# A change to a kernel

A Trainium2 kernel in raw Bass. Each change is traced through the code before it is run; then its result is given, and at the end why.

## The inputs

From the reference program:

~~~python
D_MODEL = 1024
BATCH = 1
SEQ = 256
DEPTH = 2
N_MEM = 256
ATT_GROUPS = ((128, 1), (512, 4), (2048, 16))
N_ATT_GROUPS = len(ATT_GROUPS)
ATT_HEADS = 4
ATT_HEAD_DIM = 128
ATT_WIDTH = ATT_HEADS * ATT_HEAD_DIM
Q_BLOCK = 128
HGRN_EXPAND = 128
HGRN_WIDTH = D_MODEL
HGRN_HEADS = HGRN_WIDTH // HGRN_EXPAND
HGRN_CHUNK = 64
D_FF = 2816
X_HEADS = 4
X_HEAD_DIM = D_MODEL // X_HEADS
ROPE_THETA = 10000.0
EPS = 1e-6
IN_SIZES = (N_ATT_GROUPS * ATT_WIDTH,) * 3 + (HGRN_WIDTH,) * 4 + (D_MODEL,) * 2
N_IN = sum(IN_SIZES)
HEAD_DIM = 64
D_MIX = D_MODEL
N_HEADS_A = 4
N_HEADS_B = 4
N_HEADS_C = D_MIX // HEAD_DIM - N_HEADS_A - N_HEADS_B
ROPE_DIM = HEAD_DIM // 4
ROPE_THETA_2 = 500000.0
MOBA_BLOCK = 256
MOBA_TOPK = 3
DSA_TOPK = 256
IDX_HEADS = 8
IDX_DIM = 64
N_MOD = 9
RMS_EPS = 1e-6
NEG = -1e30
D_IN = sum(SPLIT_SIZES)
_drawn_inputs = setup_inputs
def setup_inputs(seed=0):
    out = dict(first_inputs(seed))
    for name, value in second_inputs(seed + 1).items():
        if name != "x":
            out[name + "_2"] = value
    return out
def setup_inputs(seed=0):
    import zlib
    import numpy as np
    out = dict(_drawn_inputs(seed))
    spreads = {}
    factors = {'ffn1_norm': 3.086,
     'hgrn_head_norm': 4.608,
     'xattn_norm': 8.0,
     'mem_norm': 7.478,
     'ffn2_norm': 3.87,
     'qk_g_2': 8.0,
     'out_g_2': 4.01}
    for name, (base, spread) in spreads.items():
        noise = np.random.default_rng([zlib.crc32(name.encode()), seed]).standard_normal(out[name].shape)
        drawn = base * np.exp(spread * noise) if base else spread * noise
        out[name] = __import__('jax').numpy.asarray(drawn.astype(out[name].dtype))
    for name, factor in factors.items():
        out[name] = (out[name] * factor).astype(out[name].dtype)
    return out
~~~

## The kernel

This version passes the check below. Parts that the changes do not touch are left out, as marked.

~~~python
from contextlib import ExitStack
import numpy as np
import concourse.bass as bass
from concourse import mybir
F32 = mybir.dt.float32
F32R = mybir.dt.float32r
BF16 = mybir.dt.bfloat16
I32 = mybir.dt.int32
U8 = mybir.dt.uint8
ACT = mybir.ActivationFunctionType
ALU = mybir.AluOpType
AX = mybir.AxisListType
P = 128
T = 256
D = 1024
KD = D // P
DEPTH = 2
D_FF = 2816
CHUNKS = D_FF // T
EPS = 1e-6
GROUPS = ((128, 1), (512, 4), (2048, 16))
NG = len(GROUPS)
HEADS = 4
DH = 128
# ... lines 25 to 28 left out
RING = 4
# ... lines 30 to 52 left out
PER_FFN = CHUNKS
ADA_SLOTS = 4 * DEPTH * PER_FFN
MODS = 9 * KD
# ... lines 56 to 74 left out
VEC_FIN = VEC_LB + DEPTH * KD
VEC_C = VEC_FIN + KD
VEC_INV = VEC_C + KD
VEC_W = VEC_INV + 1
# ... lines 79 to 84 left out
C_SIN = C_COS + T
C_W = C_SIN + T
C_NEXT = C_W - C_OWN
LEVELS = 8
# ... lines 89 to 96 left out
def program(nc, x_t, mem_t, pos, stream, ada, vec, con, lmask, out):
    with ExitStack() as ctx:
        def sb(name, shape, dt=F32):
            return ctx.enter_context(nc.sbuf_tensor(name, shape, dt))
# ... lines 101 to 108 left out
        mem = sb("mem", [P, KD, T])
        qk_at = (nc.sbuf_base + 31) // 32 * 32
        qk = sb("qk", [P, 24, T])
        val = sb("val", [P, 2, NG * HEADS * DH])
# ... lines 113 to 121 left out
        e_buf = [sb("e0", [P, KD, T]), sb("e1", [P, KD, T])]
# ... lines 123 to 130 left out
        pos_i = at("pos_i", [P, T], qk_at, I32)
# ... lines 132 to 141 left out
        con_sb = sb("con_sb", [P, C_W])
        vec_sb = sb("vec_sb", [P, VEC_W])
        lm = sb("lm", [P, LEVELS, P], U8)
        cos1 = sb("cos1", [P, T])
        sin1 = sb("sin1", [P, T])
        rstd = sb("rstd", [P, T])
# ... lines 148 to 154 stand in the diff
        small2 = sb("small2", [P, 2 * IDX])
        one = sb("one", [P, 1])
        eps = sb("eps", [P, 1])
        silu_c = sb("silu_c", [P, KD])
        zeros = sb("zeros", [P, 512], BF16)
        ada_odd = val[:].rearrange("p a v -> p (a v)")[:, PER_FFN * T:(PER_FFN + 1) * T]
        ada_acc = val[:].rearrange("p a v -> p (a v)")[:, 0:PER_FFN * T].rearrange("p (u n) -> p u n", n=T)
        ps = ctx.enter_context(nc.psum_tensor("ps", [P, 8, 512], F32))
        def C(at, n):
            return con_sb[:, at:at + n]
# ... lines 165 to 167 left out
        first = sem("tile_done")
        s = {"tile_done": first}
        for name in (
            "dve_chain", "act_chain", "pool_chain", "w_hi_ready", "w_lo_ready", "merged_hi", "mem_hi_ready", "att_hi_ready", "o_hi_ready", "silu_done", "hidden_step", "prod_done", "x_ready", "sq_ready",
            "ss_ready", "var_ready", "rstd_ready", "h_ready", "evac_done", "forget_exp", "forget_ready", "log_ready",
            "cumsum_ready", "decay_arg", "decay_exp", "e_ready", "level_done", "level_used", "a_zeroed", "rot_done",
            "rot_scaled", "rope_done", "o_done", "o_copied", "o_ss", "o_var", "o_rstd", "o_ready", "scores_done",
            "scores_read", "max_ready", "exp_ready", "probs_ready", "pt_done", "pt_ready", "pv_done",
# ... lines 176 to 182 stand in the diff
        layer_sems = range(min(nums), max(nums) + 1)
        S = type("S", (), s)
        def slot_wait(eng, l, block, p):
# ... lines 186 to 188 left out
            else:
                before = l * (16 * USES_2[j]) + 16 * (DEPTH * USES_1[j] + p // RING + 1)
# ... lines 191 to 198 left out
        def low(dve, block, p):
# ... lines 200 to 202 left out
            nc.vector.tensor_tensor(ring_lo[:, p % RING, :], ring[:, p % RING, :],
                                    w_hi[:, p % HIGHS, :].bitcast(F32), ALU.subtract).then_inc(S.w_lo_ready, 1)
        def triple(out, w, x, start, stop, group=False):
# ... lines 206 to 211 left out
        def both(pair, k, a=0, b=T):
            return pair[0][:, k, a:b], pair[1][:, k, a:b]
        def project(pe, p, bank, src, second=None):
# ... lines 215 to 229 left out
        def stream_in(sp, l, tiles, base, last_layer):
            full = tiles // RING
            with sp.Fori(1, full) as g:
                for j in range(RING):
                    sp.wait_ge(S.tile_done, g * RING + (j - RING + 1))
                    sp.dma_start(ring[:, j, :], tile_at(g * RING + l * tiles + (base + j))).then_inc(loaded[j], 16)
            for p in range(full * RING, tiles):
                sp.wait_ge(S.tile_done, p - RING + 1)
                sp.dma_start(ring[:, p % RING, :], tile_at(l * tiles + (base + p))).then_inc(loaded[p % RING], 16)
            def ahead(l):
                for j in range(RING):
                    last = (tiles - 1 - j) // RING * RING + j
                    sp.wait_ge(S.tile_done, last + 1)
                    sp.dma_start(ring[:, j, :], tile_at(l * tiles + (base + tiles + j))).then_inc(loaded[j], 16)
            if last_layer:
                assert DEPTH == 2
                with sp.If(l < DEPTH - 1):
# ... lines 247 to 249 left out
        def tile_at(i):
            return stream[bass.ds(i, 1)].rearrange("o p n -> p (o n)")
        h2 = (h_hi, h_lo)
        def norm_act(act, chain, n, x_count, sq, src=x, between=None):
            for half in range(2):
                if x_count:
                    act.wait_ge(S.x_ready, x_count)
                nc.scalar.activation(sq[:, 4 * half:4 * half + 4, :], src[:, 4 * half:4 * half + 4, :],
# ... lines 258 to 263 stand in the diff
        def norm_pe(pe, n, sq):
            for k in range(KD):
# ... lines 266 to 269 left out
        def refine(chain, r, v):
            chain(nc.vector.scalar_tensor_tensor(out=v, in0=r, scalar=-0.5, in1=v, op0=ALU.mult, op1=ALU.mult))
            chain(nc.vector.tensor_tensor(v, v, r, ALU.mult))
            chain(nc.vector.scalar_tensor_tensor(out=r, in0=v, scalar=1.5, in1=r, op0=ALU.add, op1=ALU.mult))
        def rstd_dve(dve, chain, n):
            dve.wait_ge(S.ss_ready, n + 1)
            nc.vector.tensor_scalar(var[:], ps[:, 0, 0:T], 1.0 / D, EPS, ALU.mult, ALU.add).then_inc(S.var_ready, 1)
            dve.wait_ge(S.rstd_ready, n + 1)
            refine(chain, rstd[:], var[:])
        def norm_dve(dve, chain, n, x_count, gain, shift=None, stats=True, between=None):
            dst = e_buf[1]
            if x_count:
                dve.wait_ge(S.x_ready, x_count)
            for k in range(KD):
                ins = nc.vector.tensor_scalar(dst[:, k, :], x[:, k, :], gain[:, k:k + 1], None, ALU.mult)
            chain(ins)
            if between:
                between()
            if stats:
                rstd_dve(dve, chain, n)
            for half in range(2):
                part = dst[:, 4 * half:4 * half + 4, :]
                ins = nc.vector.tensor_tensor(part, part, rstd[:].unsqueeze(1).broadcast_to([P, 4, T]), ALU.mult)
                if shift is not None:
                    chain(ins)
                    for k in range(4 * half, 4 * half + 4):
                        ins = nc.vector.tensor_scalar(dst[:, k, :], dst[:, k, :], shift[:, k:k + 1], None, ALU.add)
                chain(ins)
                top, low_part = (b[:, 4 * half:4 * half + 4, :] for b in h2)
                chain(nc.vector.tensor_copy(top, part))
                nc.vector.tensor_tensor(low_part, part, top.bitcast(F32), ALU.subtract).then_inc(S.h_ready, 1)
# ... lines 301 to 306 stand in the diff
                        for k in range(KD):
                            if inputs and which == 0 and a == 0 and k == KD // 2:
                                pe.wait_ge(S.h_ready, inputs)
                            mm = triple(ps[:, 2 * which + i % 2, a * T:(a + 1) * T],
                                        weights(p0 + t + which, k * T + a * P, k * T + (a + 1) * P),
# ... lines 312 to 330 left out
        def ada_pool(pool, l, first, done, free):
            for i in range(PER_FFN):
                if i < 2:
                    free(i)
                else:
                    pool.wait_ge(S.ada_done, done + i - 1)
                pool.dma_start(e_buf[(i + 1) % 2][:].rearrange("p k t -> p (k t)"),
                               ada[bass.ds(l * (2 * PER_FFN) + (first + i), 1)].rearrange("o p n -> p (o n)")
                               ).then_inc(ada_loaded[(i + done) % 2], 16)
        def ada_product(dve, l, layers, done, i):
            w, sums = e_buf[(i + 1) % 2], (ada_acc[:, i, :], ada_odd)
            dve.wait_ge(ada_loaded[(i + done) % 2], l * (16 * PER_FFN) + 16 * (layers * PER_FFN + (done + i) // 2 + 1))
            for k in range(KD):
                c = silu_c[:, k:k + 1]
                if k < 2:
                    ins = nc.vector.tensor_scalar(sums[k], w[:, k, :], c, None, ALU.mult)
                else:
                    dve.wait_ge(S.ada_step, KD * (done + i) + k - 1)
                    ins = nc.vector.scalar_tensor_tensor(out=sums[k % 2], in0=w[:, k, :], scalar=c, in1=sums[k % 2],
                                                         op0=ALU.mult, op1=ALU.add)
# ... lines 351 to 367 stand in the diff
                if t == 0 or (t % 3 == 2 and t < FFN_TILES - 1):
                    i = (t + 1) // 3
                    nc.scalar.activation(g_f[:, i % 2, :], ps[:, i % 2, :], ACT.Silu).then_inc(S.silu_done, 1)
                high(act, l, block, p0 + t + HIGHS)
        def ffn_dve(dve, l, layers, block, p0, f):
            def gated(i, t):
# ... lines 374 to 381 left out
                nc.vector.tensor_tensor(g_lo[:, b, :], g_f[:, b, :], g_hi[:, b, :].bitcast(F32),
                                        ALU.subtract).then_inc(S.prod_done, 1)
# ... lines 384 to 395 left out
        def residual(dve, p_last, bank, scale, then=None):
            for b in range(4):
                dve.wait_ge(S.tile_done, p_last(b) + 1)
                if isinstance(scale, float):
                    part = x[:, 2 * b:2 * b + 2, :].rearrange("p k t -> p (k t)")
                    nc.vector.scalar_tensor_tensor(out=part, in0=ps[:, bank + b, :], scalar=scale, in1=part,
                                                   op0=ALU.mult, op1=ALU.add).then_inc(S.x_ready, 1)
                else:
                    for k in (2 * b, 2 * b + 1):
                        ins = nc.vector.scalar_tensor_tensor(
                            out=x[:, k, :], in0=ps[:, bank + b, (k % 2) * T:(k % 2 + 1) * T],
                            scalar=scale[:, k:k + 1], in1=x[:, k, :], op0=ALU.mult, op1=ALU.add)
                    ins.then_inc(S.x_ready, 1)
                if then:
                    then(b)
# ... lines 411 to 465 stand in the diff
                whole = 1.5 * 2.0 ** 23
                c1 = 6.28125
                c2 = float(np.float32(np.round((TWO_PI - c1) * 2.0 ** 21) / 2.0 ** 21))
                c3 = TWO_PI - c1 - c2
                for table, quarter in ((sin1, 0.0), (cos1, 0.25)):
                    chain(nc.vector.tensor_scalar(turn, ang, 1 / TWO_PI, quarter, ALU.mult, ALU.add))
                    chain(nc.vector.tensor_scalar(turn, turn, whole, None, ALU.add))
                    chain(nc.vector.tensor_scalar(turn, turn, whole, None, ALU.subtract))
                    chain(nc.vector.scalar_tensor_tensor(out=table[:], in0=turn, scalar=-c1, in1=ang,
                                                         op0=ALU.mult, op1=ALU.add))
                    for c in (c2, c3):
                        chain(nc.vector.scalar_tensor_tensor(out=table[:], in0=turn, scalar=-c, in1=table[:],
                                                             op0=ALU.mult, op1=ALU.add))
                    chain(nc.vector.tensor_scalar(table[:], table[:], quarter * TWO_PI, None, ALU.add))
# ... lines 480 to 485 stand in the diff
        hq_flat = hq[:].rearrange("p k t -> p (k t)")
        hi_flat = hi[:].rearrange("p a v -> p (a v)")
        def halves(buf, half):
            v = buf[:].rearrange("p k (g two c) -> p (k g) two c", two=2, c=half)
# ... lines 490 to 499 stand in the diff
                    pe.wait_ge(S.evac_done, n - 2)
# ... lines 501 to 507 left out
            def level(i):
                if i < LEVELS:
                    pe.wait_ge(S.e_ready, i + 1)
                sta, mov = (e_buf[i % 2], e_buf[i % 2]) if i < LEVELS else (hk, hq)
# ... lines 512 to 540 left out
            for hd in range(HG):
                if hd % 4 == 0:
                    pe.wait_ge(S.level_used, 2 * LEVELS + hd // 4 + 1)
# ... lines 544 to 683 left out
            for b in range(4):
                project(pe, X_O + b, 4 + b, h2)
# ... lines 686 to 692 stand in the diff
            norm_act(act, chain, 0, 0, e_buf[0], between=lambda: high(act, l, 1, FFN_A))
            for j in range(1, HIGHS):
                high(act, l, 1, FFN_A + j)
            ffn_act(act, l, 1, FFN_A, 0)
            act.wait_ge(S.ada_done, PER_FFN)
# ... lines 698 to 705 left out
            for n in range(4):
                evac(M_F + n, hk[:, 2 * n:2 * n + 2, :], n % 3, ACT.Exp, -1.0)
# ... lines 708 to 713 stand in the diff
                evac(M_I + n, hi[:, :, n * T:(n + 1) * T], (8 + n) % 3)
            def decay(i):
                act.wait_ge(S.decay_arg, i + 1)
                nc.scalar.activation(e_buf[i % 2][:], e_buf[i % 2][:], ACT.Exp).then_inc(S.decay_exp, 1)
            for i in range(LEVELS + 1):
                if i < LEVELS:
                    decay(i)
                for n in (2 * i, 2 * i + 1):
                    dst = qk[:, 2 * n:2 * n + 2, :] if n < 12 else val[:, :, (n - 12) * T:(n - 11) * T]
                    evac(M_QK + n, dst, (12 + n) % 3)
            def gate(n):
                if n < 4:
                    if n == 0:
                        act.wait_ge(S.e_ready, LEVELS)
                    evac(M_OG + n, hb[:, 2 * n:2 * n + 2, :], n % 2, ACT.Silu)
                else:
                    buf = e_buf[0] if n >= 8 else e_buf[1]
                    if n == 4:
                        act.wait_ge(S.level_done, 2 * LEVELS)
# ... lines 733 to 735 left out
            for g in range(2):
                act.wait_ge(S.o_done, g + 1)
                act.wait_ge(S.level_done, 2 * LEVELS + 2)
                part = ps[:, 4 + 2 * g:6 + 2 * g, :].rearrange("p b (a t) -> p (b a) t", a=2)
                nc.scalar.activation(hk[:, 4 * g:4 * g + 4, :], part, ACT.Copy)
# ... lines 741 to 746 stand in the diff
            gate(4)
            def exps(hd):
                act.wait_ge(S.max_ready, hd + 1)
                p = prob[hd % 2]
                nc.scalar.activation(p[:, 0:3 * P], p[:, 0:3 * P], ACT.Exp, bias=small[:, 0:1],
                                     accum_out=small[:, 2:3])
                nc.scalar.activation(p[:, 3 * P:], p[:, 3 * P:], ACT.Exp, bias=small[:, 1:2],
# ... lines 754 to 775 left out
            act.wait_ge(S.vec_ready, 1)
# ... lines 777 to 838 left out
        def one_dve(dve, l):
            chain = Chain(dve, S.dve_chain)
            dve.sem_inc(S.prod_done, 2)
            chain(nc.vector.tensor_copy(v_now[:, 0:V1_W], vec_sb[:, bass.ds(l * V1_W + VEC_1, V1_W)]))
            chain(nc.vector.tensor_copy(lb_now[:, 1, :], lb[:].rearrange("p l k -> p (l k)")[:, bass.ds(l * KD, KD)]))
            nc.vector.tensor_scalar(lb_now[:, 0, :], lb_now[:, 1, :], -1.0, 1.0, ALU.mult, ALU.add)
            nc.vector.memset(small[:, 15:16], 0.0).then_inc(S.vec_ready, 1)
            norm_dve(dve, chain, 0, 0, v_now[:, V1_FFN1:V1_FFN1 + KD],
# ... lines 847 to 856 stand in the diff
            chain(nc.vector.tensor_scalar(hk[:], hk[:], 1.0, None, ALU.add))
            for hd in range(HG):
                ins = nc.vector.reciprocal(hk[:, hd, :], hk[:, hd, :])
# ... lines 860 to 865 left out
            for hd in range(HG):
                ins = nc.vector.tensor_scalar(hk[:, hd, :], hk[:, hd, :], lb_now[:, 0, hd:hd + 1],
                                              lb_now[:, 1, hd:hd + 1], ALU.mult, ALU.add)
# ... lines 869 to 877 left out
            nc.vector.tensor_tensor_scan(b_flat, keep, b_flat, 0.0, ALU.mult, ALU.add).then_inc(S.cumsum_ready, 1)
            dve.wait_ge(S.cumsum_ready, 1)
            def args(i):
# ... lines 881 to 887 left out
                if half == 2 * RUN:
# ... lines 889 to 895 left out
                    nc.vector.tensor_tensor(e[:, :, 0, :], e[:, :, 0, :], end[1], ALU.add).then_inc(S.decay_arg, 1)
# ... lines 897 to 899 left out
                if half == RUN:
                    nc.vector.tensor_copy(hi_, b_hi).then_inc(S.decay_arg, 1)
                else:
                    nc.vector.tensor_tensor(hi_, b_hi, mid, ALU.subtract).then_inc(S.decay_arg, 1)
            def factors(i):
# ... lines 905 to 907 left out
                dve.wait_ge(S.decay_exp, i + 1)
# ... lines 909 to 954 left out
            nc.vector.tensor_scalar(hq_flat, ps[:, 4:8, :].rearrange("p b t -> p (b t)"), 1.0 / P, EPS,
                                    ALU.mult, ALU.add).then_inc(S.o_var, 1)
# ... lines 957 to 968 left out
            def o_split():
                chain(nc.vector.tensor_copy(o_hi[:], hk[:]))
                nc.vector.tensor_tensor(o_lo[:], hk[:], o_hi[:].bitcast(F32), ALU.subtract).then_inc(S.o_ready, 1)
            def att_low(hd):
                dve.wait_ge(S.att_hi_ready, hd + 1)
                nc.vector.tensor_tensor(att_lo[:, hd, :], ps[:, 7, (hd % 2) * T:(hd % 2 + 1) * T],
                                        att_hi[:, hd, :].bitcast(F32), ALU.subtract).then_inc(S.att_ready, 1)
# ... lines 976 to 1005 left out
            for hd in range(HEADS):
                parts = ((ps[:, 4, 0:3 * P], 0, 3 * P),
# ... lines 1008 to 1027 left out
            for b in range(4):
                dve.wait_ge(S.tile_done, M_YB + b + 1)
                part = e_buf[0][:, 2 * b:2 * b + 2, :].rearrange("p k t -> p (k t)")
                nc.vector.scalar_tensor_tensor(out=part, in0=part, scalar=1.0, in1=ps[:, 4 + b, :],
                                               op0=ALU.add, op1=ALU.mult).then_inc(S.yb_used, 1)
                low(dve, 1, M_YB + b + HIGHS)
            dve.wait_ge(S.yb_used, 4)
            for j in range(2):
                dve.wait_ge(S.tile_done, M_YA + j + 1)
                part = e_buf[1][:, 4 * j:4 * j + 4, :].rearrange("p k t -> p (k t)")
                nc.vector.scalar_tensor_tensor(out=part, in0=part, scalar=1.0,
                                               in1=ps[:, 2 * j:2 * j + 2, :].rearrange("p b t -> p (b t)"),
                                               op0=ALU.add, op1=ALU.mult).then_inc(S.ya_used, 1)
                dve.wait_ge(S.ya_used, 2 * j + 1)
                nc.vector.tensor_tensor(part, part, e_buf[0][:, 4 * j:4 * j + 4, :].rearrange("p k t -> p (k t)"),
                                        ALU.add).then_inc(S.ya_used, 1)
                low(dve, 1, M_YA + j + HIGHS)
            for j in range(2):
                dve.wait_ge(S.merged_hi, j + 1)
                nc.vector.tensor_tensor(h_lo[:, 4 * j:4 * j + 4, :], e_buf[1][:, 4 * j:4 * j + 4, :],
                                        h_hi[:, 4 * j:4 * j + 4, :].bitcast(F32), ALU.subtract).then_inc(S.merged, 1)
# ... lines 1049 to 1064 left out
            def x_low(hd):
                dve.wait_ge(S.att_hi_ready, HEADS + hd + 1)
                nc.vector.tensor_tensor(h_lo[:, 2 * hd:2 * hd + 2, :], ps[:, hd, :].rearrange("p (a t) -> p a t", a=2),
                                        h_hi[:, 2 * hd:2 * hd + 2, :].bitcast(F32),
                                        ALU.subtract).then_inc(S.att_ready, 1)
# ... lines 1070 to 1078 left out
            x_low(HEADS - 1)
            residual(dve, lambda b: X_O + b, 4, 1.0, lambda b: low(dve, 1, X_O + b + HIGHS))
# ... lines 1081 to 1087 stand in the diff
            def free_b(i):
                pool.wait_ge(S.h_ready, 8) if i == 0 else pool.wait_ge(S.ss_ready, 4)
# ... lines 1090 to 1092 left out
            for n in range(12):
# ... lines 1094 to 1097 left out
                nc.gpsimd.tensor_tensor(rope_a[:], part, cos1[:].unsqueeze(1).broadcast_to([P, 2, T]),
# ... lines 1099 to 1101 left out
                nc.gpsimd.tensor_tensor(part, rope_a[:], rope_b[:], ALU.add).then_inc(S.rope_done, 1)
# ... lines 1103 to 1121 left out
        with nc.Block() as block:
            @block.sync
            def _(sp):
                sp.dma_start(con_sb[:, C_OWN:C_W], con[:, C_OWN + C_NEXT:C_W + C_NEXT]).then_inc(S.load, 16)
                sp.wait_ge(S.load, 16)
# ... lines 1127 to 1153 left out
        def unit_cols(qt, i):
            n = P * (qt + 1)
# ... lines 1156 to 1165 stand in the diff
                if n >= 3:
                    pe.wait_ge(S.evac_done, n - 2)
                if n == 5:
                    pe.wait_ge(S.wi_ready, 2)
# ... lines 1170 to 1205 left out
            mm.then_inc(S.wi_ready, 1)
# ... lines 1207 to 1249 left out
            def sums(c):
                pe.wait_ge(S.l_ready, c + 1)
                if c >= 1:
                    pe.wait_ge(S.arg_ready, c)
# ... lines 1254 to 1258 left out
                nc.tensor.matmul(ps[:, 2, T:3 * P], C(C_TRI, P), ll[:, T:3 * P], start=True, stop=True,
                                 skip_group_check=True).then_inc(S.cum_done, 1)
            def weigh(n, w, v, bank, ready, used, done):
# ... lines 1262 to 1267 left out
                nc.tensor.matmul(ps[r, bank, P:T], val[:, 1, v:v + HD], w[:, T:3 * P], start=False, stop=True,
                                 skip_group_check=True).then_inc(done, 1)
# ... lines 1270 to 1288 left out
            pe.wait_ge(S.arg_ready, HEADS_2)
            pe.wait_ge(S.o_ready, 1)
            for b in range(4):
                project(pe, Z_O + b, b, h2, (S.o_ready, 2) if b == 0 else None)
# ... lines 1293 to 1299 stand in the diff
                    pe.wait_ge(S.sq_ready, 5 + k // 4 + 1)
                mm = nc.tensor.matmul(ps[:, 0, 0:T], ones, e_buf[0][:, k, :], start=(k == 0), stop=(k == KD - 1))
            mm.then_inc(S.ss_ready, 1)
        def two_act(act, l):
            chain = Chain(act, S.act_chain)
            act.sem_inc(S.silu_done, 2)
            norm_act(act, chain, 0, 0, e_buf[0], between=lambda: high(act, l, 2, FFN_C))
# ... lines 1307 to 1309 left out
            act.wait_ge(S.ada_done, PER_FFN)
            norm_act(act, chain, 1, 4, e_buf[0])
            def evac(n):
# ... lines 1313 to 1326 left out
                elif n < 11:
                    nc.scalar.activation(val[:, :, (n - 7) * T:(n - 6) * T], src, ACT.Copy).then_inc(S.evac_done, 1)
# ... lines 1329 to 1332 left out
            def head_rstd(j):
                i = j - NORMED
                act.wait_ge(S.head_var, i + 1)
# ... lines 1336 to 1341 stand in the diff
            nc.scalar.activation(w_idx[:].rearrange("p (t n) -> p t n", t=2),
                                 ps[:, 2, T:2 * T].rearrange("p (t n) -> p t n", t=2)[:, :, HD:HD + IDX],
                                 ACT.Copy).then_inc(S.wi_ready, 1)
# ... lines 1345 to 1364 left out
            def softplus(c):
                act.wait_ge(S.zm_ready, c + 1)
                if c >= 2:
                    act.wait_ge(S.l_ready, c - 1)
                zm, sp_ = st[:, c % 2, :], st[:, 2 + c % 2, :]
                chain(nc.scalar.activation(sp_, zm, ACT.Abs))
                chain(nc.scalar.activation(sp_, sp_, ACT.Exp, scale=-1.0))
                nc.scalar.activation(sp_, sp_, ACT.Ln, bias=one[:]).then_inc(S.soft_ready, 1)
            def after(i):
# ... lines 1374 to 1377 left out
                act.wait_ge(S.arg_ready, i + 1)
                nc.scalar.activation(st[:, 6 + i % 2, :], st[:, 6 + i % 2, :], ACT.Exp).then_inc(S.a_ready, 1)
                if i % 2:
                    act.wait_ge(S.pv_done, i + 1)
# ... lines 1382 to 1387 stand in the diff
                    softplus(n)
                if n >= 1:
# ... lines 1390 to 1395 left out
            nc.scalar.activation(e_buf[1][:], e_buf[1][:], ACT.Exp, scale=-0.5).then_inc(S.o_rstd, 1)
# ... lines 1397 to 1401 left out
        def two_dve(dve, l):
            chain = Chain(dve, S.dve_chain)
            dve.sem_inc(S.prod_done, 2)
            chain(nc.vector.tensor_copy(v_now[:], vec_sb[:, bass.ds(l * V2_W + VEC_2, V2_W)]))
# ... lines 1406 to 1432 stand in the diff
            def rope(j):
                at, n = ropes[j]
                r = HD if n == 1 else P
                if j >= NORMED:
# ... lines 1437 to 1439 left out
                    nc.vector.tensor_scalar(vv, ps[:, 3, :], 1.0 / HD, EPS, ALU.mult, ALU.add).then_inc(S.head_var, 1)
# ... lines 1441 to 1461 left out
            dve.wait_ge(S.wi_ready, 2)
# ... lines 1463 to 1496 left out
            def soften(n):
# ... lines 1498 to 1502 left out
                nc.vector.scalar_tensor_tensor(out=p[:, 0:3 * P], in0=ps[:, 4 + n % 2, 0:3 * P], scalar=HD ** -0.5,
                                               in1=mask, op0=ALU.mult, op1=ALU.add).then_inc(S.scores_read, 1)
# ... lines 1505 to 1515 left out
            for n in range(HEADS_2 + 1):
                if n < HEADS_2:
                    soften(n)
                    dve.wait_ge(S.z_done, n + 1)
                    nc.vector.scalar_tensor_tensor(out=st[:, n % 2, :], in0=ps[:, n % 2, 0:3 * P], scalar=HD ** -0.5,
                                                   in1=C(C_M3, 3 * P), op0=ALU.mult,
                                                   op1=ALU.add).then_inc(S.zm_ready, 1)
                    normalise(n)
                    dve.wait_ge(S.soft_ready, n + 1)
                    if n >= 2:
                        dve.wait_ge(S.cum_done, n - 1)
                    nc.vector.scalar_tensor_tensor(out=st[:, 4 + n % 2, :], in0=st[:, n % 2, :], scalar=0.0,
                                                   in1=st[:, 2 + n % 2, :], op0=ALU.max,
                                                   op1=ALU.add).then_inc(S.l_ready, 1)
                if n >= 1:
                    i = n - 1
                    dve.wait_ge(S.cum_done, i + 1)
                    if i >= 2:
                        dve.wait_ge(S.o_done, i - 1)
                    nc.vector.tensor_tensor(st[:, 6 + i % 2, :], st[:, i % 2, :], ps[:, 2, 0:3 * P],
                                            ALU.subtract).then_inc(S.arg_ready, 1)
            vv, rr = (e[:].rearrange("p k t -> p (k t)") for e in e_buf)
            dve.wait_ge(S.o_ss, 1)
            nc.vector.tensor_scalar(vv, ps[:, 4:8, :].rearrange("p b t -> p (b t)"), 1.0 / HD, EPS,
                                    ALU.mult, ALU.add).then_inc(S.o_var, 1)
            dve.wait_ge(S.o_rstd, 1)
            refine(chain, rr, vv)
            for half in range(2):
# ... lines 1544 to 1548 left out
                part, top, low_part = (b[:, 4 * half:4 * half + 4, :] for b in (hk, h_hi, h_lo))
                chain(nc.vector.tensor_copy(top, part))
                nc.vector.tensor_tensor(low_part, part, top.bitcast(F32), ALU.subtract).then_inc(S.o_ready, 1)
            residual(dve, lambda b: Z_O + b, 0, parts[5], lambda b: low(dve, 2, Z_O + b + HIGHS))
# ... lines 1553 to 1559 stand in the diff
            def free_d(i):
                pool.wait_ge(S.h_ready, 6) if i == 0 else pool.wait_ge(S.ss_ready, 3)
            ada_pool(pool, l, 2 * DEPTH * PER_FFN, 0, free_c)
            for j, (at, n) in enumerate(ropes):
# ... lines 1564 to 1576 left out
                nc.gpsimd.tensor_tensor(part, rope_a[0:r, 0:n, :], rope_b[0:r, 0:n, :],
                                        ALU.add).then_inc(S.rope_done, 1)
# ... lines 1579 to 1597 left out
        with nc.Block() as block:
            @block.sync
            def _(sp):
                sp.dma_start(out.rearrange("(k p) t -> p k t", p=P), x[:]).then_inc(S.store, 16)
                sp.wait_ge(S.store, 16)
def constants():
# ... lines 1604 to 1637 left out
    lm = np.zeros((P, LEVELS, P), np.float32)
# ... lines 1639 to 1708 left out
def kernel(**inputs):
# ... lines 1710 to 1717 left out
    con, lm = constants()
# ... lines 1719 to 1723 left out
        "pos": np.ascontiguousarray(a["positions"]), "stream": np.stack(tiles), "ada": mods, "vec": vectors(a),
# ... lines 1725 to 1733 left out
~~~

## The check

Each version is built for the chip and then run in the instruction-level simulator with its race detector on. The run must end, and the outputs must be finite and agree with the reference within bounds. A version can fail by a data race, a semaphore race, a deadlock, NaN or inf, wrong values, a read of memory that it has not written, or a refusal by the build. The simulator fills memory that was never written with NaN and refuses most reads of bytes that still belong to an earlier tile.

## Change 1, to the kernel above

~~~diff
--- before.py
+++ after.py
@@ -148,7 +148,7 @@
         var = sb("var", [P, T])
         v_now = sb("v_now", [P, V2_W])
         mod = sb("mod", [P, MODS])
-        mod_sum = sb("mod_sum", [P, 2 * ADA_SLOTS])
+        mod_sum = sb("mod_sum", [P, 2 * PER_FFN + 2 * ADA_SLOTS])
         lb = sb("lb", [P, DEPTH, KD])
         lb_now = sb("lb_now", [P, 2, KD])
         small = sb("small", [P, 16])
@@ -176,7 +176,7 @@
             "att_ready", "yb_used", "ya_used", "merged", "mem_ready", "store", "load", "vec_ready",
             "ada_step", "ada_done", "ada_summed", "mod_ready", "head_sq", "head_ss", "head_var", "head_rs", "head_ready", "ki_ready",
             "logit_done", "relu_ready", "relu_used", "mask_ready", "z_done", "zm_ready", "soft_ready",
-            "l_ready", "cum_done", "arg_ready", "a_ready", "wi_ready", "last",
+            "l_ready", "mem_loaded", "con_loaded", "x_loaded", "lm_loaded", "cum_done", "arg_ready", "a_ready", "wi_ready", "last",
         ):
             s[name] = sem(name)
         nums = [v.num for v in s.values()]
@@ -258,6 +258,7 @@
                                      ACT.Square).then_inc(S.sq_ready, 1)
             if between:
                 between()
+            nc.scalar.preload_act_table_set("natural_log_exp_and_others")
             act.wait_ge(S.var_ready, n + 1)
             chain(nc.scalar.activation(rstd[:], var[:], ACT.Ln))
             nc.scalar.activation(rstd[:], rstd[:], ACT.Exp, scale=-0.5).then_inc(S.rstd_ready, 1)
@@ -301,6 +302,8 @@
         def ffn_pe(pe, p0, f, n):
             def gate_up(i, t, inputs=None):
                 for which, done in ((0, S.silu_done), (1, S.prod_done)):
+                    if f == 0 and i == 1 and which == 1:
+                        pe.wait_ge(S.mod_ready, 1)
                     pe.wait_ge(done, i + (CHUNKS * f + 1))
                     pe.wait_ge(S.w_lo_ready, p0 + t + which + 1)
                     for a in range(2):
@@ -351,17 +354,17 @@
                 ins.then_inc(S.ada_step, 1)
             dve.wait_ge(S.ada_step, KD * (done + i) + KD)
             nc.vector.tensor_tensor(sums[0], sums[0], sums[1], ALU.add).then_inc(S.ada_done, 1)
-        def ada_pe(pe, done):
-            pe.wait_ge(S.ada_done, done + PER_FFN)
+        def ada_pe(pe):
             for i in range(PER_FFN):
                 for n in range(2):
-                    mm = nc.tensor.matmul(ps[:, 1, 2 * i + n:2 * i + n + 1], ada_acc[:, i, n * P:(n + 1) * P],
+                    mm = nc.tensor.matmul(ps[:, 3, 2 * i + n:2 * i + n + 1], ada_acc[:, i, n * P:(n + 1) * P],
                                           ones[:, 0:1], start=True, stop=True)
             mm.then_inc(S.ada_summed, 1)
-        def ada_dve(dve, l, chain, first, n):
+        def ada_dve(dve, l, group, n):
             dve.wait_ge(S.ada_summed, n)
-            chain(nc.vector.tensor_copy(mod_sum[:, bass.ds(l * (4 * PER_FFN) + 2 * first, 2 * PER_FFN)],
-                                        ps[:, 1, 0:2 * PER_FFN]))
+            nc.vector.tensor_copy(mod_sum[:, bass.ds(l * (4 * PER_FFN) + 2 * PER_FFN * group, 2 * PER_FFN)],
+                                  ps[:, 3, 0:2 * PER_FFN]).then_inc(S.mod_ready, 1)
+            dve.wait_ge(S.mod_ready, n)
         def ffn_act(act, l, block, p0, f):
             for t in range(FFN_TILES):
                 act.wait_ge(S.tile_done, p0 + t + 1)
@@ -411,55 +414,49 @@
         with nc.Block() as block:
             @block.sync
             def _(sp):
-                sp.dma_start(con_sb[:], con[:, 0:C_W]).then_inc(S.load, 16)
+                sp.dma_start(pos_i[:], pos.broadcast_to([P, T])).then_inc(S.load, 16)
                 sp.dma_start(vec_sb[:], vec).then_inc(S.load, 16)
-                sp.dma_start(pos_i[:], pos.broadcast_to([P, T])).then_inc(S.load, 16)
-                sp.dma_start(e_buf[1][:].rearrange("p k t -> p (k t)")[:, 0:LEVELS * P], lmask).then_inc(S.load, 16)
-                sp.dma_start(mem[:], mem_t.rearrange("(k p) t -> p k t", p=P)).then_inc(S.load, 16)
-                sp.dma_start(x[:], x_t.rearrange("(k p) t -> p k t", p=P)).then_inc(S.load, 16)
+                sp.dma_start(mem[:], mem_t.rearrange("(k p) t -> p k t", p=P)).then_inc(S.mem_loaded, 16)
+                sp.dma_start(con_sb[:], con[:, 0:C_W]).then_inc(S.con_loaded, 16)
+                sp.dma_start(x[:], x_t.rearrange("(k p) t -> p k t", p=P)).then_inc(S.x_loaded, 16)
+                sp.dma_start(e_buf[1][:].rearrange("p k t -> p (k t)")[:, 0:LEVELS * P], lmask).then_inc(S.lm_loaded, 16)
                 for j in range(RING):
                     sp.dma_start(ring[:, j, :], stream[j]).then_inc(loaded[j], 16)
-                sp.wait_ge(S.load, 96)
+                sp.wait_ge(S.con_loaded, 16)
+                sp.wait_ge(S.x_loaded, 16)
             @block.gpsimd
             def _(pool):
                 nc.gpsimd.memset(zeros[:], 0.0)
                 nc.gpsimd.memset(one[:], 1.0)
                 nc.gpsimd.memset(eps[:], EPS).then_inc(S.vec_ready, 1)
+                nc.gpsimd.memset(val[:], 0.0).then_inc(S.vec_ready, 1)
             @block.tensor
             def _(pe):
+                pe.wait_ge(S.con_loaded, 16)
                 norm_pe(pe, 0, e_buf[0])
             @block.scalar
             def _(act):
                 chain = Chain(act, S.act_chain)
-                act.wait_ge(S.load, 96)
                 act.wait_ge(S.vec_ready, 1)
+                act.wait_ge(S.decay_arg, 1)
+                nc.scalar.preload_act_table_set("natural_log_exp_and_others")
+                nc.scalar.activation(lb[:], lb[:], ACT.Exp).then_inc(S.decay_exp, 1)
+                act.wait_ge(S.mem_loaded, 16)
                 norm_act(act, chain, 0, 0, e_buf[0], mem)
-                act.wait_ge(S.decay_arg, 1)
-                nc.scalar.activation(lb[:], lb[:], ACT.Exp).then_inc(S.decay_exp, 1)
+                act.wait_ge(S.load, 32)
+                nc.scalar.activation(silu_c[:], vec_sb[:, VEC_C:VEC_C + KD], ACT.Silu)
                 act.wait_ge(S.rot_scaled, 1)
                 nc.scalar.activation(sin1[:], sin1[:], ACT.Sin)
                 nc.scalar.activation(cos1[:], cos1[:], ACT.Sin)
-                nc.scalar.activation(silu_c[:], vec_sb[:, VEC_C:VEC_C + KD], ACT.Silu)
             @block.vector
             def _(dve):
                 chain = Chain(dve, S.dve_chain)
-                dve.wait_ge(S.load, 96)
-                nc.vector.tensor_copy(lm[:].rearrange("p a b -> p (a b)"),
-                                      e_buf[1][:].rearrange("p k t -> p (k t)")[:, 0:LEVELS * P])
-                rstd_dve(dve, chain, 0)
-                nc.vector.tensor_tensor(mem[:], mem[:], rstd[:].unsqueeze(1).broadcast_to([P, KD, T]), ALU.mult)
+                dve.wait_ge(S.load, 32)
                 lbv = vec_sb[:, VEC_LB:VEC_LB + DEPTH * KD].rearrange("p (l k) -> p l k", l=DEPTH)
                 top = small[:, 0:KD]
                 chain(nc.vector.tensor_tensor(top, lbv[:, 0, :], lbv[:, 1, :], ALU.max))
                 nc.vector.tensor_tensor(lb[:], lbv, top.unsqueeze(1).broadcast_to([P, DEPTH, KD]),
                                         ALU.subtract).then_inc(S.decay_arg, 1)
-                dve.wait_ge(S.decay_exp, 1)
-                chain(nc.vector.tensor_tensor(top, lb[:, 0, :], lb[:, 1, :], ALU.add))
-                chain(nc.vector.reciprocal(top, top))
-                chain(nc.vector.tensor_tensor(lb[:], lb[:], top.unsqueeze(1).broadcast_to([P, DEPTH, KD]), ALU.mult))
-                chain(nc.vector.tensor_tensor(lb[:, 1, :], lb[:, 0, :], lb[:, 1, :], ALU.add))
-                chain(nc.vector.tensor_tensor(lb[:, 1, :], lb[:, 1, :], lb[:, 0, :], ALU.subtract))
-                chain(nc.vector.tensor_tensor(lb[:, 0, :], lb[:, 0, :], lb[:, 0, :], ALU.subtract))
                 ang, turn = rope_a[:, 0, :], rope_b[:, 0, :]
                 chain(nc.vector.tensor_copy(ang, pos_i[:]))
                 chain(nc.vector.tensor_scalar(ang, ang, vec_sb[:, VEC_INV:VEC_INV + 1], None, ALU.mult))
@@ -480,6 +477,18 @@
                     pi = float(np.nextafter(np.float32(np.pi), np.float32(0)))
                     chain(nc.vector.tensor_scalar(table[:], table[:], pi, -pi, ALU.min, ALU.max))
                 nc.vector.memset(small[:, 15:16], 0.0).then_inc(S.rot_scaled, 1)
+                rstd_dve(dve, chain, 0)
+                nc.vector.tensor_tensor(mem[:], mem[:], rstd[:].unsqueeze(1).broadcast_to([P, KD, T]), ALU.mult)
+                dve.wait_ge(S.decay_exp, 1)
+                chain(nc.vector.tensor_tensor(top, lb[:, 0, :], lb[:, 1, :], ALU.add))
+                chain(nc.vector.reciprocal(top, top))
+                chain(nc.vector.tensor_tensor(lb[:], lb[:], top.unsqueeze(1).broadcast_to([P, DEPTH, KD]), ALU.mult))
+                chain(nc.vector.tensor_tensor(lb[:, 1, :], lb[:, 0, :], lb[:, 1, :], ALU.add))
+                chain(nc.vector.tensor_tensor(lb[:, 1, :], lb[:, 1, :], lb[:, 0, :], ALU.subtract))
+                chain(nc.vector.tensor_tensor(lb[:, 0, :], lb[:, 0, :], lb[:, 0, :], ALU.subtract))
+                dve.wait_ge(S.lm_loaded, 16)
+                nc.vector.tensor_copy(lm[:].rearrange("p a b -> p (a b)"),
+                                      e_buf[1][:].rearrange("p k t -> p (k t)")[:, 0:LEVELS * P])
         nc.all_engine_barrier(sems_to_clear=layer_sems)
         levels = [P >> i for i in range(LEVELS)]
         b_flat = hb[:].rearrange("p k t -> p (k t)")
@@ -490,10 +499,12 @@
             return v[:, :, 0, :], v[:, :, 1, :]
         def one_pe(pe, l):
             norm_pe(pe, 0, e_buf[0])
+            ada_pe(pe)
             ffn_pe(pe, FFN_A, 0, 0)
-            ada_pe(pe, 0)
             pe.wait_ge(S.x_ready, 4)
             norm_pe(pe, 1, e_buf[0])
+            pe.wait_ge(S.ada_done, PER_FFN)
+            ada_pe(pe)
             pe.wait_ge(S.h_ready, 4)
             for n in range(12):
                 if n >= 3:
@@ -686,7 +697,6 @@
             pe.wait_ge(S.x_ready, 12)
             norm_pe(pe, 3, e_buf[0])
             ffn_pe(pe, FFN_B, 1, 3)
-            ada_pe(pe, PER_FFN)
         def one_act(act, l):
             chain = Chain(act, S.act_chain)
             act.sem_inc(S.silu_done, 2)
@@ -708,6 +718,7 @@
             for n in range(4):
                 evac(M_Q + n, hq[:, 2 * n:2 * n + 2, :], (4 + n) % 3, ACT.Copy, P ** -0.5)
             evac(M_I, hi[:, :, 0:T], 8 % 3)
+            nc.scalar.preload_act_table_set("natural_log_exp_and_others")
             act.wait_ge(S.forget_ready, 1)
             nc.scalar.activation(hb[:], hb[:], ACT.Ln).then_inc(S.log_ready, 1)
             for n in range(1, 4):
@@ -741,6 +752,7 @@
                 nc.scalar.activation(hq[:, 4 * g:4 * g + 4, :], part, ACT.Square).then_inc(S.o_copied, 1)
             gate(2)
             gate(3)
+            nc.scalar.preload_act_table_set("natural_log_exp_and_others")
             act.wait_ge(S.o_var, 1)
             chain(nc.scalar.activation(hi_flat, hq_flat, ACT.Ln))
             nc.scalar.activation(hi_flat, hi_flat, ACT.Exp, scale=-0.5).then_inc(S.o_rstd, 1)
@@ -847,10 +859,11 @@
                      between=lambda: low(dve, 1, FFN_A))
             for j in range(1, HIGHS):
                 low(dve, 1, FFN_A + j)
+            ada_dve(dve, l, 0, 1)
             ffn_dve(dve, l, 0, 1, FFN_A, 0)
             residual(dve, lambda b: FFN_A + FFN_TILES - 1, 4, 0.5)
             norm_dve(dve, chain, 1, 4, v_now[:, V1_MIX:V1_MIX + KD],
-                     between=lambda: ada_dve(dve, l, chain, 0, 1))
+                     between=lambda: ada_dve(dve, l, 1, 2))
             for n in range(4):
                 low(dve, 1, M_F + n + HIGHS)
             dve.wait_ge(S.evac_done, 4)
@@ -1081,7 +1094,6 @@
             norm_dve(dve, chain, 3, 12, v_now[:, V1_FFN2:V1_FFN2 + KD])
             ffn_dve(dve, l, 0, 1, FFN_B, 1)
             residual(dve, lambda b: FFN_B + FFN_TILES - 1, 4, 0.5)
-            ada_dve(dve, l, chain, PER_FFN, 2)
         def one_pool(pool, l):
             def free_a(i):
                 pool.wait_ge(S.h_ready, 2) if i == 0 else pool.wait_ge(S.ss_ready, 1)
@@ -1156,10 +1168,12 @@
             return slice(i * n, (i + 1) * n)
         def two_pe(pe, l):
             norm_pe(pe, 0, e_buf[0])
+            ada_pe(pe)
             ffn_pe(pe, FFN_C, 0, 0)
-            ada_pe(pe, 0)
             pe.wait_ge(S.x_ready, 4)
             norm_pe(pe, 1, e_buf[0])
+            pe.wait_ge(S.ada_done, PER_FFN)
+            ada_pe(pe)
             pe.wait_ge(S.h_ready, 4)
             def tile(n):
                 p = Z_QI + n
@@ -1293,7 +1307,6 @@
             pe.wait_ge(S.x_ready, 8)
             norm_pe2(pe)
             ffn_pe(pe, FFN_D, 1, 2)
-            ada_pe(pe, PER_FFN)
         def norm_pe2(pe):
             for k in range(KD):
                 if k % 4 == 0:
@@ -1336,6 +1349,7 @@
                 part = e_buf[1][:, 2 * i:2 * i + 2, :]
                 chain(nc.scalar.activation(part, e_buf[0][:, 2 * i:2 * i + 2, :], ACT.Ln))
                 nc.scalar.activation(part, part, ACT.Exp, scale=-0.5).then_inc(S.head_rs, 1)
+            nc.scalar.preload_act_table_set("natural_log_exp_and_others")
             for n in range(4):
                 evac(n)
             act.wait_ge(S.wi_ready, 1)
@@ -1382,6 +1396,7 @@
                     nc.scalar.activation(hk[:, i // 2, :], ps[:, 7, 0:T], ACT.Copy).then_inc(S.att_ready, 1)
                     act.wait_ge(S.o_done, i + 1)
                     nc.scalar.activation(hk[:, 4 + i // 2, :], ps[:, 3, 0:T], ACT.Copy).then_inc(S.o_copied, 1)
+            nc.scalar.preload_act_table_set("natural_log_exp_and_others")
             for n in range(HEADS_2 + 1):
                 if n < HEADS_2:
                     exps(n)
@@ -1406,27 +1421,24 @@
             parts = [mod[:, i * KD:(i + 1) * KD] for i in range(9)]
             def add_bias(group, end):
                 to = slice(group * KD, end * KD)
-                chain(nc.vector.tensor_tensor(mod[:, to], mod_sum[:, bass.ds(l * MODS + to.start, to.stop - to.start)],
+                chain(nc.vector.tensor_tensor(mod[:, to], mod_sum[:, bass.ds(l * MODS + (2 * PER_FFN + to.start), to.stop - to.start)],
                                               v_now[:, V2_ADA + to.start:V2_ADA + to.stop], ALU.add))
-            def ada_dve_two(first, n):
-                dve.wait_ge(S.ada_summed, n)
-                chain(nc.vector.tensor_copy(
-                    mod_sum[:, bass.ds(l * (4 * PER_FFN) + (4 * DEPTH * PER_FFN + 2 * first), 2 * PER_FFN)],
-                    ps[:, 1, 0:2 * PER_FFN]))
             def gain(i):
                 chain(nc.vector.scalar_tensor_tensor(out=parts[3 * i + 1], in0=parts[3 * i + 1], scalar=1.0,
                                                      in1=v_now[:, V2_NORM + i * KD:V2_NORM + (i + 1) * KD],
                                                      op0=ALU.add, op1=ALU.mult))
-            add_bias(0, 5)
+            add_bias(0, 3)
             gain(0)
-            gain(1)
             chain(nc.vector.tensor_scalar(parts[2], parts[2], 0.5, None, ALU.mult))
             norm_dve(dve, chain, 0, 0, parts[1], parts[0], between=lambda: low(dve, 2, FFN_C))
             for j in range(1, HIGHS):
                 low(dve, 2, FFN_C + j)
+            ada_dve(dve, l, 2 * DEPTH, 1)
+            add_bias(3, 5)
+            gain(1)
             ffn_dve(dve, l, DEPTH, 2, FFN_C, 0)
             residual(dve, lambda b: FFN_C + FFN_TILES - 1, 4, parts[2])
-            norm_dve(dve, chain, 1, 4, parts[4], parts[3], between=lambda: ada_dve_two(0, 1))
+            norm_dve(dve, chain, 1, 4, parts[4], parts[3], between=lambda: ada_dve(dve, l, 2 * DEPTH + 1, 2))
             add_bias(5, 9)
             gain(2)
             chain(nc.vector.tensor_scalar(parts[8], parts[8], 0.5, None, ALU.mult))
@@ -1553,7 +1565,6 @@
             norm_dve(dve, chain, 2, 8, parts[7], parts[6])
             ffn_dve(dve, l, DEPTH, 2, FFN_D, 1)
             residual(dve, lambda b: FFN_D + FFN_TILES - 1, 4, parts[8])
-            ada_dve_two(PER_FFN, 2)
         def two_pool(pool, l):
             def free_c(i):
                 pool.wait_ge(S.h_ready, 2) if i == 0 else pool.wait_ge(S.ss_ready, 1)
~~~

### Trace

1. The hunks in order.
- `mod_sum` grows by `2 * PER_FFN` = 22 columns.
- Four DMA semaphores are added.
- Table preloads are put in front of Ln/Exp work.
- `gate_up` gains a `mod_ready` wait.
- `ada_pe` loses its wait and moves from PSUM bank 1 to bank 3. `ada_dve` indexes by group and signals `mod_ready`.
- The load block gets split waits, a new order and a Pool memset of `val`.
- `one_*` and `two_*` sum the previous half's products at the start and drop the sums at the end.
- The bias read moves by 22 columns, and `add_bias(0, 5)` splits into (0, 3) and (3, 5).

2. Load block semaphores. `S.load` now receives only `pos_i` and `vec_sb`, 32 in all, and both DVE and ACT wait for 32, the full count. mem, con, x and lm have one DMA each and waits of 16. The Trainium skill's DMA page says only the full count means that all data landed, and that two DMAs sharing a semaphore spoil intermediate waits. No intermediate wait exists here.

3. First readers of each load. PE takes `ones` from `con_sb` after `con_loaded`. ACT squares `mem` after `mem_loaded`. DVE multiplies `mem` only after `ss_ready`, which follows PE, which follows ACT's `sq_ready`, which follows the DMA. `vec_sb` and `pos_i` sit behind `load` 32. `lmask` sits behind `lm_loaded` at the DVE copy, and nothing in the block touches `e_buf[1]` otherwise, since `norm_act` uses `e_buf[0]`. `x` is awaited by SP before the barrier. All readers are covered.

4. Could the reordering deadlock? DVE: load, `decay_arg`, rotary tables, `rot_scaled`, `rstd_dve` (needs `ss_ready` 1), then `decay_exp`. ACT: `decay_arg` 1, Exp and inc `decay_exp`, squares, `var_ready` 1, `rstd_ready`, then `rot_scaled`. PE needs only con and the squares. DVE signals `decay_arg` and `rot_scaled` before its first wait on ACT or PE, so there is no cycle.

5. `small[:, 0:KD]` holds `top` (columns 0 to 7) and the memset touches column 15, so they are disjoint. DVE rewrites `top` after `decay_exp`, which follows the subtraction that read it. `lb` alternates DVE, ACT, DVE through `decay_arg` and `decay_exp`.

6. `vec_ready` reaches 2 by two Pool memsets in a row, and ACT waits for 1. Both increments come from one engine; the first belongs to `eps`, and ACT touches no `val` in this block. The barrier clears the range later. `val` is a separate `sb` from `qk`, where `pos_i` lies, so the zeroing does not hit positions. The addresses of `rope_a` and `rope_b` are left out.

7. Who writes `ada_acc` before the first `ada_pe` in `one_pe`? With l = 0 nothing has been produced, and `memset(val[:], 0.0)` supplies zeros: `val` has 3072 columns and `ada_acc` uses 11*256 = 2816. The read is initialised. In later passes the first sum reads products left by `FFN_B` or `FFN_D` before the layer boundary. The layer loop itself is left out; `layer_sems` restarting their counts implies a clearing barrier there, and `x` already crosses it unsignalled to its readers.

8. Could DVE overwrite `ada_acc` while PE reads it at the start? The first `ada_product` is inside `ffn_dve`, placed after `ada_dve(dve, l, 0, 1)`, which waits for `ada_summed` 1. That increment sits on the last of the 22 matmuls, and the Trainium skill says matmuls complete in order. The WAR is closed. For the second sum, PE waits for `ada_done` 11, and DVE's next product is in the next FFN, well after `ada_summed` 2.

9. Bank 3 against the FFN. `gate_up` uses bank `2 * which + i % 2`: i=0 gives banks 0 and 2, i=1 gives 1 and 3. DVE's copy of `ps[:, 3, 0:22]` could collide with i=1, which=1. The new wait `mod_ready` 1 stands exactly there, and that increment rides on the copy. Trips i=3 to 9 follow it. With f=1 the second copy was finished long before, by the next step.

10. Second sum, bank 3 again. PE passes `x_ready` 4 before it, by which time bank 3's last FFN reader (i=9) is done, since the residual follows the last tile. Afterwards PE waits `h_ready` 4. `norm_dve` calls `between` before any of its `h_ready` increments, and `ada_dve` waits `mod_ready` 2, so the copy has finished before any projection or head-sum matmul. This also covers the bank 3 use in `two_*`.

11. Deadlock in a layer: DVE waits `ada_summed` 1 after its norm and its `low` calls; PE issues `ada_pe` straight after `norm_pe`, needing only squares. PE's `mod_ready` wait at i=1 needs only that DVE step. For the second, DVE's 11 products all precede the residual, as the old PE wait after the FFN also required. No cycle.

12. Column arithmetic. Phase p (0..7) is summed as group p+1 into columns 22(p+1). Writes: `one` l=0 at 0 and 22, l=1 at 44 and 66; `two` l=0 at 88 and 110, l=1 at 132 and 154. The last ends at 176, inside 22+176=198. Group 0 is the zeros and is never read.

13. Reads begin at 22+72l. l=0: `add_bias(0,3)` 22..46 and (3,5) 46..62 were written in `one`; (5,9) 62..94 needs group 4 (88..110), copied earlier in the same pass. l=1: (0,3) 94..118 needs groups 4 and 5, written at l=0. (3,5) 118..134 needs group 6 at 132, copied immediately before. (5,9) 134..166 needs group 7 (154..176), copied in `between` just before it. Could (3,5) read stale columns? `ada_dve` waits `mod_ready` after its copy, which closes the same-engine read the skill warns about. Phase 7 is unused in either version.

14. `gain(1)` now follows the first norm, but parts 3 and 4 are used only by norm 1. `parts[2]` takes columns 16..24, covered by (0,3).

15. Preloads carry no tensor operand. They precede Ln and Exp, whose set holds both by the skill; Copy is filler in every set. The method's signature is not shown, nor how Silu or Sin get their loads after it; a backend pass places loads, says the skill.

16. Space grows by 88 bytes per partition; the total cannot be formed. No fault was established. The riskiest new access is the bank 3 copy beside FFN matmuls, closed by `pe.wait_ge(S.mod_ready, 1)`; next is the split at l=1, whose column 132 is written just in time. A pass is forecast, with residual doubt in the omitted lines.

Verdict before the run: it passes the check (chance of passing: 82 in 100).

### Result

The version passed the check. It also gave the right result on a Trainium2 chip.

## Why change 1 passed

A near version failed with a data race:

~~~text
PsumBankConflict: PSUM bank conflict (core 0): PE WRITE(ps) and the earlier DVE READ(ps) both use PSUM bank 1, partitions 0-31, and nothing orders them: the earlier instruction is DVE instruction #59 and engine PE is only synchronized with DVE instructions through #58.
Prior Instruction I-8467 : DVE TensorCopy out=[dt.float32@mod_sum_set:R[DVE_tmp_8472][[198, 128], [1, 22]]] in=[dt.float32@ps_set+512:[[4096, 128], [1, 22]]]  update:S[dve_chain]++1
[cut]
~~~

From that version to this one (the hunks that bear on the fault; 2 others are left out):

~~~diff
--- before.py
+++ after.py
@@ -303,4 +303,6 @@
             def gate_up(i, t, inputs=None):
                 for which, done in ((0, S.silu_done), (1, S.prod_done)):
+                    if f == 0 and i == 1 and which == 1:
+                        pe.wait_ge(S.mod_ready, 1)
                     pe.wait_ge(done, i + (CHUNKS * f + 1))
                     pe.wait_ge(S.w_lo_ready, p0 + t + which + 1)
@@ -356,11 +358,12 @@
             for i in range(PER_FFN):
                 for n in range(2):
-                    mm = nc.tensor.matmul(ps[:, 1, 2 * i + n:2 * i + n + 1], ada_acc[:, i, n * P:(n + 1) * P],
+                    mm = nc.tensor.matmul(ps[:, 3, 2 * i + n:2 * i + n + 1], ada_acc[:, i, n * P:(n + 1) * P],
                                           ones[:, 0:1], start=True, stop=True)
             mm.then_inc(S.ada_summed, 1)
-        def ada_dve(dve, l, chain, group, n):
+        def ada_dve(dve, l, group, n):
             dve.wait_ge(S.ada_summed, n)
-            chain(nc.vector.tensor_copy(mod_sum[:, bass.ds(l * (4 * PER_FFN) + 2 * PER_FFN * group, 2 * PER_FFN)],
-                                        ps[:, 1, 0:2 * PER_FFN]))
+            nc.vector.tensor_copy(mod_sum[:, bass.ds(l * (4 * PER_FFN) + 2 * PER_FFN * group, 2 * PER_FFN)],
+                                  ps[:, 3, 0:2 * PER_FFN]).then_inc(S.mod_ready, 1)
+            dve.wait_ge(S.mod_ready, n)
         def ffn_act(act, l, block, p0, f):
             for t in range(FFN_TILES):
~~~

The risky spot is the first sum. `ada_pe` now runs before `ffn_pe`, so DVE copies `ps[:, 3, 0:2 * PER_FFN]` out while PE is free to start the FFN.

In `gate_up` the bank is `2 * which + i % 2`, so bank 3 is first rewritten at i=1, which=1. The wait there for `prod_done` 2 is already met by `dve.sem_inc(S.prod_done, 2)` and orders nothing. Whether the `w_lo_ready` wait would order the copy depends on `HIGHS`, whose value is not printed. The wait that orders it whatever that value is `pe.wait_ge(S.mod_ready, 1)`, with the increment carried by the copy itself.

The near version kept the sum in bank 1 and signalled only `dve_chain`, with no PE wait for it. Its message names DVE `TensorCopy` I-8467 reading `ps` at +512, that is bank 1, then a PE write with PE synchronized only through #58. The write is likely i=1, which=0, since the message does not name the matmul. The message gives the rule: same bank and partitions, nothing ordering them. The PSUM page has the same rule for the chip.

The second sum is closed by order: `between()` precedes the norm's `h_ready` increments, and PE waits for `h_ready` 4. That wait also protected the old first copy in bank 1, when `ada_pe` ran after the FFN.

In `one` at l = 0 the first sum reads zeros written by `nc.gpsimd.memset(val[:], 0.0)`; in later passes it reads the products of the pass before. Also the bias columns shift by the same 22.

The trace in hindsight. The forecast was right. Step 9 decided it, with step 10 for the second sum; the near message confirms the hazard that step 9 raised.

Step 12 is false in "Phase p (0..7) is summed": only phases 0 to 6 are summed, into columns 22 to 176. Phase 7 is never summed here, and its place would start at 176.

Step 7 inferred the clearing barrier between layers from left-out lines. Step 15 left the preload calls open. Step 6 left the rotary buffers' addresses open, and step 16 the space total. The pass settles these for this build and simulator run, and the separate chip run gave the right result.

To carry over. When a PSUM sum and its copy are moved ahead of a matmul loop, find the first later matmul that writes that bank and check for a wait on the copy's own increment, or on that of a later compute instruction of the copying engine, as `h_ready` 4 is for the second sum. A pre-incremented semaphore such as `prod_done` does not supply that order at a count that the pre-increment already meets.
